# A change to a kernel

A Trainium2 kernel in Tile. Each change is traced through the code before it is run; then its result is given, and at the end why.

## The inputs

From the reference program:

~~~python
D_MODEL = 1024
BATCH = 1
SEQ = 512
DEPTH = 2
GRID_W = 64
CTX_LEN = 256
HEAD_DIM = 64
N_HEADS_A = 8
N_KV_A = 2
N_HEADS_B = 8
N_HEADS_C = 8
N_KV_C = 2
MIX_WIDTH = HEAD_DIM * (N_HEADS_A + N_HEADS_B + N_HEADS_C)
Q_BLOCK = 128
NB_ROWS = 8
NB_COLS = 16
WINDOW = 128
ROPE_THETA = 10000.0
EPS = 1e-6
IN_SIZES = (
    N_HEADS_A * HEAD_DIM, N_KV_A * HEAD_DIM, N_KV_A * HEAD_DIM,
    N_HEADS_B * HEAD_DIM, N_HEADS_B * HEAD_DIM, N_HEADS_B * HEAD_DIM,
    N_HEADS_C * HEAD_DIM, N_KV_C * HEAD_DIM, N_KV_C * HEAD_DIM,
    MIX_WIDTH,
)
IN_WIDTH = sum(IN_SIZES)
kernel_name = "hybrid_parallel_groups_flow_backbone"
_drawn_inputs = setup_inputs
def setup_inputs(seed: int = 0) -> dict:
    key = jax.random.key(seed)
    ks = jax.random.split(key, 14)
    f32 = jnp.float32
    n_rel = (2 * NB_ROWS - 1, 2 * NB_COLS - 1)
    return {
        "x": jax.random.normal(ks[0], (BATCH, SEQ, D_MODEL), f32),
        "c": jax.random.normal(ks[1], (BATCH, D_MODEL), f32),
        "ctx": jax.random.normal(ks[2], (BATCH, CTX_LEN, D_MODEL), f32),
        "c_ctx": jax.random.normal(ks[3], (D_MODEL,), f32),
        "norm_w": 1.0 + 0.05 * jax.random.normal(ks[4], (DEPTH, D_MODEL), f32),
        "ada_w": jax.random.normal(ks[5], (DEPTH, D_MODEL, 3 * D_MODEL), f32) * D_MODEL ** -0.5,
        "ada_b": 0.02 * jax.random.normal(ks[6], (DEPTH, 3 * D_MODEL), f32),
        "w_in": jax.random.normal(ks[7], (DEPTH, D_MODEL, IN_WIDTH), f32) * D_MODEL ** -0.5,
        "w_out": jax.random.normal(ks[8], (DEPTH, MIX_WIDTH, D_MODEL), f32) * MIX_WIDTH ** -0.5,
        "q_norm_a": 1.0 + 0.05 * jax.random.normal(ks[9], (DEPTH, HEAD_DIM), f32),
        "k_norm_a": 1.0 + 0.05 * jax.random.normal(ks[10], (DEPTH, HEAD_DIM), f32),
        "rpb_b": 0.1 * jax.random.normal(ks[11], (DEPTH, N_HEADS_B) + n_rel, f32),
        "sink_c": 0.5 * jax.random.normal(ks[12], (DEPTH, N_HEADS_C), f32),
        "final_norm_w": 1.0 + 0.05 * jax.random.normal(ks[13], (D_MODEL,), f32),
    }
def setup_inputs(seed=0):
    import zlib
    import numpy as np
    out = dict(_drawn_inputs(seed))
    spreads = {}
    factors = {'norm_w': 2.723,
     'ada_b': 2.702,
     'q_norm_a': 8.0,
     'k_norm_a': 8.0,
     'rpb_b': 8.0,
     'sink_c': 64.0}
    for name, (base, spread) in spreads.items():
        noise = np.random.default_rng([zlib.crc32(name.encode()), seed]).standard_normal(out[name].shape)
        drawn = base * np.exp(spread * noise) if base else spread * noise
        out[name] = __import__('jax').numpy.asarray(drawn.astype(out[name].dtype))
    for name, factor in factors.items():
        out[name] = (out[name] * factor).astype(out[name].dtype)
    return out
~~~

## The kernel

This version passes the check below. Parts that the changes do not touch are left out, as marked.

~~~python
from contextlib import ExitStack
import numpy as np
import concourse.bacc as bacc
import concourse.bass as bass
import concourse.tile as tile
from concourse import mybir
from concourse.bass_utils import run_bass_kernel_spmd
from concourse.masks import make_identity
F32 = mybir.dt.float32
F32R = mybir.dt.float32r
AF = mybir.ActivationFunctionType
OP = mybir.AluOpType
AX = mybir.AxisListType
PSUM = bass.MemoryType.PSUM
D = 1024
KT = 8
NT = 512
NCX = 256
NA = NT + NCX
HD = 64
FT = 12
EPS = 1e-6
NEG = -1.0e30
RPB = 8 * 15 * 31
RPAD = 32
FT_ORDER = (0, 1, 2, 3, 8, 9, 10, 11, 4, 5, 6, 7)
PLAN = [[("kv", 0), ("c", 0)], [("v", 0), ("c", 1)], [("c", 2)], [("g", 0), ("c", 3)], [("b", 0)], [("b", 1)],
        [("v", 1), ("b", 2)], [("b", 3), ("g", 1)]]
KEEP = 3
RSPAN = 7 * 31 + 48
CFG = dict(hp=600, hpf=600, pj=2, T=2, O=1, P=6, qt=5, kt=3, vt=4, gt=4, wh=5, ws=3, pt=3, bm=2, tA=1, OT=1, u=1, tl=1, ab="pj", tR=1, map={}, ada=2, h0=300, h1=1000, a0=9, H=2, hr=0, cp="A", cv="A", w0="D", w1=("D", "D"), w2=(("D", "D"), ("D", "D")), hb="D", ws_="P")
WT_A_KV, WT_A, WT_BV, WT_BG = 0, 1, 5, 7
WF_BQ, WF_BK, WF_CQ, WF_CK, WF_CV, WF_CG = 0, 4, 8, 12, 13, 14
SM_C, SM_NW, SM_AB, SM_FW = 0, 16, 32, 80
SM_N = 88
BC_QN, BC_KN, BC_SINK = 0, 128, 256
BC_N = 272
EN = dict(qdk="D", q0="D", q1="P", q2="P", q3="P", cqlo="P", cklo="P", ckcp="D", cr0="P", cr1="P", cr2="P", sq="D", spl="DP", fin="P", tab="P")
def body(tc, xT, small, bcast, rpb, adaw, wt, wf, wo, trigA, trigC, mskB, mskC, outT):
    nc = tc.nc
    es = ExitStack()
    const = es.enter_context(tc.tile_pool(name="const", bufs=1))
    wpool = es.enter_context(tc.tile_pool(name="w", bufs=CFG["wh"]))
    hpool = es.enter_context(tc.tile_pool(name="h", bufs=16))
    qkv = es.enter_context(tc.tile_pool(name="qkv", bufs=1))
    dram = es.enter_context(tc.tile_pool(name="dram", bufs=1, space=bass.MemoryType.DRAM))
    ps = es.enter_context(tc.tile_pool(name="ps", bufs=1, space=PSUM))
    ident = const.tile([128, 128], F32)
    make_identity(nc, ident)
    identr = const.tile([128, 128], F32R)
    nc.vector.tensor_copy(identr, ident)
    sm = const.tile([128, SM_N], F32)
    nc.sync.dma_start(sm, small)
    bc = const.tile([128, BC_N], F32)
    nc.sync.dma_start(bc, bass.AP(tensor=bcast.tensor, offset=bcast.offset, ap=[[0, 128], [1, BC_N]]))
    ones = const.tile([128, 2], F32)
    nc.vector.memset(ones, 1.0)
    mhalf = const.tile([128, 8], F32)
    nc.vector.memset(mhalf, -0.5)
    onesw = const.tile([128, 64], F32)
    nc.vector.memset(onesw, 1.0)
    negsink = const.tile([128, 16], F32)
    nc.vector.tensor_scalar(negsink, bc[:, BC_SINK:BC_SINK + 16], -1.0, None, op0=OP.mult)
    def pj():
        return ps.tile([128, 512], F32, name="pj", bufs=CFG["pj"])
    Sbig = ps.tile([128, 1536], F32)
    def psT():
        return ps.tile([128, 512], F32, name="T", bufs=CFG["T"])
    def after(inst, name):
        tc.add_manual_dep(inst.ins, name, mybir.DependencyInfo(mybir.DependencyClass.NoSync,
                                                               mybir.DependencyReason.DATA), reason="bank")
    Obig = ps.tile([128, 512], F32)
    opv = {"half": 0}
    def psO():
        return Obig
    def half_O():
        opv["half"] ^= 1
        return Obig[:, 256 * opv["half"]:256 * opv["half"] + 256]
    silu_c = const.tile([128, KT, 2], F32)
    th_c = const.tile([128, KT, 2], F32)
    cT = sm[:, SM_C:SM_C + 16].rearrange("p (k s) -> p k s", s=2)
    nc.scalar.activation(th_c, cT, AF.Tanh, scale=0.5)
    nc.vector.scalar_tensor_tensor(silu_c, th_c, 1.0, cT, op0=OP.add, op1=OP.mult)
    nc.vector.tensor_scalar(silu_c, silu_c, 0.5, None, op0=OP.mult)
    modT = {(l, t): const.tile([128, KT, 2], F32, name=f"mod{l}_{t}") for l in range(2) for t in range(3)}
    ADA = [((0, 1, j), (0, 0, j)) for j in range(KT)] + [((0, 2, j), (0, 2, j + 1)) for j in range(0, KT, 2)]
    ADA += [((1, 1, j), (1, 0, j)) for j in range(KT)] + [((1, 2, j), (1, 2, j + 1)) for j in range(0, KT, 2)]
    def ada_load(k, pool, tag, bufs):
        sts = []
        for half in range(2):
            st = pool.tile([128, 4, 256], F32, name="ada", tag=tag, bufs=bufs)
            nc.sync.dma_start(st, adaw[k, half])
            sts.append(st)
        return sts
    def ada(k, sts, bank):
        pm = bank()
        nc.vector.memset(pm[:, 0:256], 0.0)
        for half, st in enumerate(sts):
# ... lines 99 to 101 left out
        sb = wpool.tile([128, 256], F32, name="adasb", bufs=1)
# ... lines 103 to 105 left out
        for i, (l, third, j) in enumerate(ADA[k]):
            m = modT[l, third][:, j, :]
            nc.vector.tensor_reduce(m, pm[:, 256 + i * 128:384 + i * 128].rearrange("p (g q) -> p q g", g=4)[:, 0:2, :],
                                    axis=AX.X, op=OP.add)
            if third == 1:
                nc.vector.tensor_scalar(m, m, abw[:, l, 0, j:j + 1], abw[:, l, 1, j:j + 1], op0=OP.mult, op1=OP.add)
            else:
                c = SM_AB + l * 24 + third * 8 + j
                nc.vector.tensor_scalar(m, m, sm[:, c:c + 1], None, op0=OP.add)
    abw = const.tile([128, 2, 2, KT], F32)
    for l in range(2):
        nw = sm[:, SM_NW + l * 8:SM_NW + l * 8 + 8]
        nc.vector.tensor_copy(abw[:, l, 0, :], nw)
        nc.vector.scalar_tensor_tensor(abw[:, l, 1, :], sm[:, SM_AB + l * 24 + 8:SM_AB + l * 24 + 16], 1.0, nw,
                                       op0=OP.add, op1=OP.mult)
    wlo = {"n": 0, "by": CFG["w0"]}
    def split(src, shape):
        hi = wpool.tile([128, 512], F32R, name="wh")
        lo = wpool.tile([128, 512], F32R, name="wl")
        nc.scalar.activation(hi, src, AF.Copy)
        wlo["n"] += 1
        eng = nc.vector if wlo["by"][wlo["n"] % len(wlo["by"])] == "D" else nc.gpsimd
        eng.tensor_sub(lo, src, hi.bitcast(F32))
        a, b = shape
        return hi.rearrange("p (a b) -> p a b", a=a), lo.rearrange("p (a b) -> p a b", a=a)
    def load_w1(dram_ap, i, shape):
        st = wpool.tile([128, 512], F32, name="ws", bufs=CFG["ws"])
        nc.sync.dma_start(st, dram_ap[:, i * 512:(i + 1) * 512])
        return split(st, shape)
    def load_w(dram_ap, shape):
        return [load_w1(dram_ap, i, shape) for i in range(2)]
    def load_wf(l, s):
        return load_w(wf[l, s], (4, 128))
    def load_wt(l, s):
        return load_w(wt[l, s, 0], (2, 256)) + load_w(wt[l, s, 1], (2, 256))
    hh, hl = {}, {}
    turn = {}
    def en(kind):
        turn[kind] = turn.get(kind, -1) + 1
        return nc.vector if EN[kind][turn[kind] % len(EN[kind])] == "D" else nc.gpsimd
    def cols(h, c0, n):
        return h[0][:, c0:c0 + n] if c0 < NT else h[1][:, c0 - NT:c0 - NT + n]
    def new_h():
        return (hpool.tile([128, NT], F32R, name="hL"), hpool.tile([128, NCX], F32R, name="hC"))
    def proj_f(l, s, need_ctx, bank, done):
        w = load_wf(l, s)
        for c0, n in ((0, NT), (NT, NCX)):
# ... lines 153 to 166 left out
    def proj_t(l, s, tiles, bank, done):
        banks = early.pop((l, s), None)
        w = None if banks else load_wt(l, s)
        for t2 in range(0, tiles, 2):
            p = banks.pop(0) if banks else bank()
            for t in range(0 if w is None else 2):
                i = 0
                c0 = (t2 + t) * 128
                for kt in range(KT):
                    wh, wl = w[kt // 2]
                    r = kt % 2
                    for a, b in ((hh, wh), (hh, wl), (hl, wh)):
                        nc.tensor.matmul(p[:, t * 256:(t + 1) * 256], cols(a[kt], c0, 128), b[:, r, :],
                                         start=(i == 0), stop=(i == 23))
                        i += 1
                    yield 3 * 256 / 2400
            with tc.high_priority(offset=CFG["hp"]):
                done(p[:, 0:512].rearrange("p (t c) -> p t c", t=2), t2)
    def add_sq(sums, x, kt, n, pool, bank=psO):
        sq = pool.tile([128, NT], F32, name="sq", bufs=3)
        nc.scalar.activation(sq[:, 0:n], x, AF.Square)
        if kt == 0:
            sums.append(sq)
            return
        en("sq").tensor_add(sums[0][:, 0:n], sums[0][:, 0:n], sq[:, 0:n])
        if kt == KT - 1:
            pss = bank()
            for t in range(n // 128):
                nc.tensor.matmul(pss[:, 2 * t:2 * t + 2], sums[0][:, t * 128:(t + 1) * 128], ones,
                                 start=(t == 0), stop=True, skip_group_check=True)
            sums.append(pss)
    def rstd_rows(pss, n, pool, out):
        k = n // 128
        rstd = pool.tile([128, 4], F32, name="rstd", bufs=2)
        nc.vector.tensor_scalar(rstd[:, 0:k], pss[:, 0:2 * k].rearrange("p (t s) -> p t s", s=2)[:, :, 0],
                                1.0 / D, EPS, op0=OP.mult, op1=OP.add)
        nc.gpsimd.tensor_tensor(rstd[:, 0:k], rstd[:, 0:k], mhalf[:, 0:k], op=OP.pow)
        for t in range(k):
            nc.tensor.transpose(out[:, t * 128:(t + 1) * 128], rstd[:, t:t + 1].to_broadcast([128, 128]), ident)
        return out
    xsrc = {0: [xT[kt * 128:(kt + 1) * 128, :] for kt in range(KT)]}
    SETS = ((0, NT), (NT, NA))
    with tc.tile_pool(name="p0", bufs=1, reuse_waits="tile") as p0:
        xs = {}
        rb = {}
        def load_x(s):
            c0, c1 = SETS[s]
            for kt in range(KT):
                x = p0.tile([128, c1 - c0], F32, name=f"x{s}", bufs=8)
                nc.sync.dma_start(x, xT[kt * 128:(kt + 1) * 128, c0:c1])
                xs[s, kt] = x
        def norm_x(s):
            n = SETS[s][1] - SETS[s][0]
            sums = []
            for kt in range(KT):
                add_sq(sums, xs[s, kt], kt, n, p0, lambda: Obig[:, s * 8:])
            r = p0.tile([128, n], F32, name=f"rb{s}")
            nc.scalar.activation(r, rstd_rows(sums[1], n, p0, Sbig[:, s * 512:s * 512 + n])[:, 0:n], AF.Copy)
            rb[s] = r
        def make_h(kt, s):
            A, B = [modT[0, t][:, kt, s:s + 1] for t in (1, 0)]
            n = SETS[s][1] - SETS[s][0]
            x = xs[s, kt]
            nc.vector.scalar_tensor_tensor(x, x, A, rb[s], op0=OP.mult, op1=OP.mult)
            nc.scalar.activation(hh[kt][s], x, AF.Identity, bias=B)
            if kt % 2 == s:
                nc.vector.scalar_tensor_tensor(hl[kt][s], x, B, hh[kt][s].bitcast(F32), op0=OP.add, op1=OP.subtract)
            else:
                nc.gpsimd.tensor_scalar(x, x, B, None, op0=OP.add)
                nc.gpsimd.tensor_sub(hl[kt][s], x, hh[kt][s].bitcast(F32))
        load_x(0)
        sts = {0: ada_load(0, p0, "ada", CFG["a0"])}
# ... lines 239 to 244 left out
        for kt in range(KT):
# ... lines 246 to 272 left out
    def newQ():
        return qkv.tile([128, NA], F32R, name="qt", bufs=CFG["qt"])
    def newK():
        return qkv.tile([128, 2, NA], F32R, name="kt", bufs=CFG["kt"])
    def newV():
        return qkv.tile([128, 6, 2, 2, 64], F32R, name="vt", bufs=CFG["vt"])
    def new_u(j):
        if j in (7, 8):
            t = newK()
            return [[(0, t[:, x])] for x in range(2)]
        if j == 9:
            t = qkv.tile([128, 2, NA], F32R, name="ut", tag="vt", bufs=CFG["vt"])
            return [[(0, t[:, x])] for x in range(2)]
        if j == 10:
            return [[(0, newQ())] for x in range(2)]
        return [[(0, a), (NT, b)] for a, b in (new_h(), new_h())]
    def split_u(t, uf, n, k):
        for (c0, hi), (_, lo) in zip(*t):
            c1 = min(n, c0 + hi.shape[-1])
            if c0 < n:
                nc.scalar.activation(hi[:, 0:c1 - c0], uf[:, c0:c1], AF.Copy)
                en("spl").tensor_sub(lo[:, 0:c1 - c0], uf[:, c0:c1], hi[:, 0:c1 - c0].bitcast(F32))
    def reload(l, j, pool):
        n = NT if l else NA
        ft = FT_ORDER[j]
        uf = pool.tile([128, NA], F32, name="uf", tag="gt", bufs=CFG["gt"])
        t = new_u(j)
        nc.sync.dma_start(uf[:, 0:n], udram[l, ft][:, 0:n])
        split_u(t, uf, n, j)
        ua[0][ft], ua[1][ft] = t
    def ucols(t, c0, n):
        b, tile_ = [x for x in t if x[0] <= c0][-1]
        return tile_[:, c0 - b:c0 - b + n]
    def load_wo(l, d):
        w = {}
        for i in (0, 2, 1):
            st = wpool.tile([128, 512], F32, name="ws", bufs=CFG["ws"])
            nc.sync.dma_start(st, wo[l, d, i])
            w[i] = split(st, (4, 128))
        return w
    def out_mm(p, w, ft, c0, n):
        wh, wl = w[ft // 4]
        r = ft % 4
        for i, (a, b) in enumerate(((wh, 0), (wh, 1), (wl, 0))):
            nc.tensor.matmul(p[:, 0:n], a[:, r, :], ucols(ua[b][ft], c0, n), start=(ft == FT_ORDER[0] and i == 0),
                             stop=(ft == FT_ORDER[-1] and i == 2))
    heads = {}
    out_banks = [pj, pj, lambda: Sbig[:, 0:512], psT, psT]
    def head(l, pool):
        n = NT
        for j in range(FT - KEEP):
            reload(l, j, pool)
        for d in range(CFG["H"]):
            w = load_wo(l, d)
            p = out_banks[d]()
            for j in range(FT - 1):
                while FT_ORDER[j] not in ua[0]:
                    yield 0.5
                out_mm(p, w, FT_ORDER[j], 0, n)
                yield 3 * n / 2400
            heads[d] = p, w
    for l in range(2):
        last = l == 1
        with tc.tile_pool(name=f"p1_{l}", bufs=1, reuse_waits="tile") as p1:
            mixers(tc, nc, l, last, p1, ps, const, dict(locals()))
        with tc.tile_pool(name=f"p2_{l}", bufs=1, reuse_waits="tile") as p2:
            gate = modT[l, 2]
            for si, (c0, c1) in enumerate(((0, NT),) if last else SETS):
                n = c1 - c0
                s = 0 if last else si
                wlo["by"] = CFG["w2"][l][si]
                pss = []
                xs = []
                for d in range(KT):
                    xr = p2.tile([128, NT], F32, name="xr", bufs=3)
                    nc.sync.dma_start(xr[:, 0:n], xsrc[l][d][:, c0:c1])
                    if si == 0 and d in heads:
                        p, w = heads.pop(d)
                        fts = FT_ORDER[-1:]
                    else:
                        w = load_wo(l, d)
                        p = out_banks[d % len(out_banks)]()
                        fts = FT_ORDER
                    for ft in fts:
                        out_mm(p, w, ft, c0, n)
                    x = p2.tile([128, n], F32, name=f"xn{si}", bufs=8)
                    nc.vector.scalar_tensor_tensor(x, p[:, 0:n], gate[:, d, s:s + 1], xr[:, 0:n],
                                                   op0=OP.mult, op1=OP.add)
                    add_sq(pss, x, d, n, p2)
                    if last:
                        nc.scalar.activation(x, x, AF.Copy, scale=sm[:, SM_FW + d:SM_FW + d + 1])
                    else:
                        if s == 0:
                            xd = dram.tile([128, NT], F32, name=f"x1_{d}")
                            nc.scalar.dma_start(xd, x)
                            xsrc.setdefault(1, []).append(xd)
                        z = p2.tile([128, n], F32, name=f"z{si}", bufs=8)
                        nc.scalar.activation(z, x, AF.Copy, scale=modT[1, 1][:, d, s:s + 1])
                        x = z
                    xs.append(x)
                rb = rstd_rows(pss[1], n, p2, psT())
                for kt in range(KT):
                    y = xs[kt]
                    nc.vector.tensor_mul(y, y, rb[:, 0:n])
                    if last:
                        (nc.scalar if kt % 2 else nc.sync).dma_start(outT[kt * 128:(kt + 1) * 128, c0:c1], y)
                        continue
                    if s == 0:
                        hh[kt], hl[kt] = [None, None], [None, None]
                    for h in (hh, hl):
                        h[kt][s] = hpool.tile([128, n], F32R, name="hC" if s else "hL")
                    B = modT[1, 0][:, kt, s:s + 1]
                    nc.scalar.activation(hh[kt][s], y[:, 0:n], AF.Identity, bias=B)
                    if CFG["hb"][kt % len(CFG["hb"])] == "P":
                        hf = p2.tile([128, NT], F32, name="hf", bufs=2)
                        nc.gpsimd.tensor_scalar(hf[:, 0:n], y[:, 0:n], B, None, op0=OP.add)
                        nc.gpsimd.tensor_sub(hl[kt][s], hf[:, 0:n], hh[kt][s].bitcast(F32))
                    else:
                        nc.vector.scalar_tensor_tensor(hl[kt][s], y[:, 0:n], B, hh[kt][s].bitcast(F32),
                                                       op0=OP.add, op1=OP.subtract)
    es.close()
def mixers(tc, nc, l, last, p1, ps, const, env):
    g_ = env
    en, tabk = g_["en"], g_["tabk"]
    (pj, Sbig, psT, psO, half_O, opv, after, ADA, wlo, proj_f, proj_t, ada, ada_load, ident, identr, bc, onesw, mhalf, negsink, udram, dram, hpool, rpb,
     trigA, trigC, mskB, mskC) = [g_[k] for k in (
         "pj", "Sbig", "psT", "psO", "half_O", "opv", "after", "ADA", "wlo", "proj_f", "proj_t", "ada", "ada_load", "ident", "identr", "bc", "onesw", "mhalf",
         "negsink", "udram", "dram", "hpool", "rpb", "trigA", "trigC", "mskB", "mskC")]
    nq = 4 if last else 6
    ncol = nq * 128
    need_cq = not last
    def slot(name, dt=F32):
        tag = CFG["map"].get(name, name)
        return p1.tile([128, NA], dt, name=name, tag=tag, bufs=CFG[tag])
    newQ, newK, newV = [g_[k] for k in ("newQ", "newK", "newV")]
    def newG():
        return slot("gt")
    turns = {}
    def copy(out, src, kind):
        n = turns[kind] = turns.get(kind, -1) + 1
        if CFG[kind][n % len(CFG[kind])] == "A":
            nc.scalar.activation(out, src, AF.Copy)
        else:
            nc.vector.tensor_copy(out, src)
    tabs = {}
    def tables_a(l, j):
        base = slot("P").rearrange("p (c t f) -> p c t f", c=2, f=64)
        nc.sync.dma_start(base, trigA)
        nw = p1.tile([128, 64], F32, name="nw", bufs=1)
# ... lines 422 to 424 left out
        for c in range(2):
            if j:
                t = tabk[c] = const.tile([128, 6, 64], F32, name=f"tabk{c}", bufs=1)
            else:
                t = p1.tile([128, 6, 64], F32, name=f"tabq{c}", tag=f"tab{c}", bufs=1)
# ... lines 430 to 432 left out
    def rope_a(p, t2, tabs, e):
        src = p[:, :, 0:128].rearrange("p t (h f) -> p t h f", h=2)
        if e is nc.gpsimd:
            qs = p1.tile([128, 4, 64], F32, name="qs", bufs=2)
            nc.scalar.activation(qs.rearrange("p (t h) f -> p t h f", t=2), src, AF.Copy)
            src = qs.rearrange("p (t h) f -> p t h f", t=2)
        sq = p1.tile([128, 4, 64], F32, name="tA", bufs=CFG["tA"])
        t1 = p1.tile([128, 4, 64], F32, name="tC", bufs=1)
        t2_ = p1.tile([128, 4, 64], F32, name="tB", bufs=CFG["tA"])
# ... lines 442 to 449 left out
        ss = p1.tile([128, 4], F32, name="ssA", bufs=2)
        nc.vector.tensor_reduce(ss, sq, axis=AX.X, op=OP.add)
# ... lines 452 to 457 left out
    def a_kv(bank):
        kd = [newK() for _ in range(2)]
        V = newV()
        def done(p, t2):
            r = rope_a(p, t2, tabk, nc.vector)
            next(r)
            v_copy(V, p[:, :, 128:256], t2)
            t1 = next(r)
            for t in range(2):
                qd = p1.tile([128, 2, 2, 2, 64], F32R, name="qd", bufs=2)
                src = t1[:, 2 * t:2 * t + 2, None, :].to_broadcast([128, 2, 2, 64])
                nc.scalar.activation(qd[:, :, 0], src, AF.Copy)
                en("qdk").tensor_sub(qd[:, :, 1], src, qd[:, :, 0].bitcast(F32))
                T = psT()
                for h in range(2):
                    for x in range(2):
                        nc.tensor.transpose(T[:, (2 * h + x) * 128:(2 * h + x + 1) * 128].bitcast(F32R),
                                            qd[:, h, x].rearrange("p d f -> p (d f)"), identr)
                for h in range(2):
                    nc.scalar.activation(kd[h][:, :, (t2 + t) * 128:(t2 + t + 1) * 128],
                                         T[:, h * 256:(h + 1) * 256].rearrange("p (x c) -> p x c", x=2), AF.Copy)
        yield from proj_t(l, WT_A_KV, 6, bank, done)
        return kd, V
    def v_copy(V, src, t2):
        src = src.rearrange("p t (h f) -> p t h f", h=2)
        hi = V[:, t2:t2 + 2, :, 0, :]
        copy(hi, src, "cv")
        nc.vector.tensor_sub(V[:, t2:t2 + 2, :, 1, :], src, hi.bitcast(F32))
    def g_silu(G, p, t2, off=128):
        src = p[:, :, off:off + 128]
        th = p1.tile([128, 2, 128], F32, name="th", bufs=1)
        nc.scalar.activation(th, src, AF.Tanh, scale=0.5)
        nc.vector.scalar_tensor_tensor(G[:, t2 * 128:(t2 + 2) * 128].rearrange("p (t c) -> p t c", t=2), th, 1.0,
                                       src, op0=OP.add, op1=OP.mult)
    def a_pair(i, bank):
        Q = [newQ() for _ in range(2)]
        G = newG()
        def done(p, t2):
            e = en(f"q{i}")
            r = rope_a(p, t2, tabs, e)
            next(r)
            g_silu(G, p, t2)
            t1 = next(r)
            qd = p1.tile([128, 4, 128], F32R, name="qd", bufs=2)
            nc.scalar.activation(qd[:, :, 0:64], t1, AF.Copy)
            e.tensor_sub(qd[:, :, 64:128], t1, qd[:, :, 0:64].bitcast(F32))
            T = psT()
            for t in range(2):
                for h in range(2):
                    nc.tensor.transpose(T[:, (2 * h + t) * 128:(2 * h + t + 1) * 128].bitcast(F32R),
                                        qd[:, 2 * t + h], identr)
            for h in range(2):
                nc.scalar.activation(Q[h][:, t2 * 128:(t2 + 2) * 128], T[:, h * 256:(h + 1) * 256], AF.Copy)
        yield from proj_t(l, WT_A + i, nq, bank, done)
        return Q, G
    def b_qk(i, bank):
        Q = [newQ() for _ in range(2)]
        def done_q(p, c0, n):
            for h in range(2):
                o, x = 64 * h, 64 * (1 - h)
                nc.scalar.activation(Q[h][o:o + 64, c0:c0 + n], p[o:o + 64], AF.Copy, scale=0.125)
                nc.vector.scalar_tensor_tensor(Q[h][x:x + 64, c0:c0 + n], p[o:o + 64], 0.125,
                                               Q[h][o:o + 64, c0:c0 + n].bitcast(F32),
                                               op0=OP.mult, op1=OP.subtract)
        yield from proj_f(l, WF_BQ + i, need_cq, bank, done_q)
        K = [newK() for _ in range(2)]
        def done_k(p, c0, n):
            for h in range(2):
                o, x = 64 * h, 64 * (1 - h)
                k = K[h]
                nc.scalar.activation(k[o:o + 64, 0, c0:c0 + n], p[o:o + 64], AF.Copy)
                nc.vector.tensor_sub(k[o:o + 64, 1, c0:c0 + n], p[o:o + 64], k[o:o + 64, 0, c0:c0 + n].bitcast(F32))
                nc.vector.tensor_copy(k[x:x + 64, :, c0:c0 + n], k[o:o + 64, :, c0:c0 + n].bitcast(F32))
        yield from proj_f(l, WF_BK + i, True, bank, done_k)
        return Q, K
    def b_v(m, bank):
        V = [newV() for _ in range(2)]
        def done(p, t2):
            for x in range(2):
                v_copy(V[x], p[:, :, x * 128:x * 128 + 128], t2)
        yield from proj_t(l, WT_BV + m, 6, bank, done)
        return V
    def b_g(m, bank):
        G = [newG() for _ in range(2)]
        def done(p, t2):
            for x in range(2):
                g_silu(G[x], p, t2, x * 128)
        yield from proj_t(l, WT_BG + m, nq, bank, done)
        return G
    def tables_c():
        for c in range(2):
            t = p1.tile([128, NT], F32, name=f"tabx{c}", tag=f"tab{c}", bufs=1)
            nc.sync.dma_start(t, trigC[c])
            tabs["C", c] = t
    def rowmajor(ap):
        return ap.rearrange("p (r c) -> p c r", r=8)
    def colmajor(ap):
        return ap.rearrange("p (c r) -> p c r", r=8)
    def rope_c(s, scale, need_ctx, bank):
        q = p1.tile([128, NT], F32, name="tA", bufs=CFG["tA"])
        r = slot("tR")
        def done(p, c0, n):
            if c0:
                nc.scalar.activation(r[:, NT:NA], p, AF.Copy, scale=scale)
            else:
                nc.scalar.activation(rowmajor(q), colmajor(p), AF.Copy, scale=scale)
        yield from proj_f(l, s, need_ctx, bank, done)
        sw = p1.tile([128, NT], F32, name="tB", bufs=CFG["tA"])
# ... lines 566 to 571 left out
    def c_q(i, bank):
        r = yield from rope_c(WF_CQ + i, 0.125, need_cq, bank)
        Q = [newQ() for _ in range(2)]
        for h in range(2):
            o, x = 64 * h, 64 * (1 - h)
            nc.scalar.activation(Q[h][o:o + 64, 0:ncol], r[o:o + 64, 0:ncol], AF.Copy)
            en("cqlo").tensor_sub(Q[h][x:x + 64, 0:ncol], r[o:o + 64, 0:ncol], Q[h][o:o + 64, 0:ncol].bitcast(F32))
        return Q
    def c_kv(bank):
        r = yield from rope_c(WF_CK, 1.0, True, bank)
        K = [newK() for _ in range(2)]
# ... lines 583 to 589 left out
        def done(p, c0, n):
            if c0:
                nc.scalar.activation(v[:, NT:NA], p, AF.Copy)
            else:
                nc.scalar.activation(rowmajor(v[:, 0:NT]), colmajor(p), AF.Copy)
        yield from proj_f(l, WF_CV, True, bank, done)
        V = newV()
        for t2 in range(0, 6, 2):
            T = psT()
# ... lines 599 to 602 left out
    def c_g(i, bank):
        G = newG()
        def done(p, c0, n):
            th = p1.tile([128, NT], F32, name="th", bufs=1)
            nc.scalar.activation(th[:, 0:n], p, AF.Tanh, scale=0.5)
            nc.vector.scalar_tensor_tensor(G[:, c0:c0 + n], th[:, 0:n], 1.0, p, op0=OP.add, op1=OP.mult)
        yield from proj_f(l, WF_CG + i, need_cq, bank, done)
        return G
    def c_pair(i, bank):
        Q = yield from c_q(i, bank)
        G = yield from c_g(i, bank)
        return Q, G
    def newP():
        return slot("P")
    def pt_copy(T, n):
        hi = p1.tile([128, 512], F32R, name="pth", bufs=CFG["pt"])
        lo = p1.tile([128, 512], F32R, name="ptl", bufs=CFG["pt"])
        copy(hi[:, 0:n], T[:, 0:n], "cp")
        nc.vector.tensor_sub(lo[:, 0:n], T[:, 0:n], hi[:, 0:n].bitcast(F32))
        return hi, lo
    def pv(O, v, pt, o, c0, n, first, final):
        for x in range(2):
            a = nc.tensor.matmul(O[:, c0:c0 + n], v, pt[x][:, o:o + n], start=first and x == 0,
                                 stop=final and x == 1, skip_group_check=True)
            if first and x == 0 and "last" in opv:
                after(a, opv["last"])
            if final and x == 1:
                opv["last"] = a.ins.name
    def o_out(O, OT, h, c0, n):
        tmp = p1.tile([64, 512], F32, name="otmp", bufs=1)
        nc.scalar.activation(tmp[:, 0:n], O[64:128, 0:n], AF.Copy)
        nc.vector.tensor_add(OT[64 * h:64 * h + 64, c0:c0 + n], O[0:64, 0:n], tmp[:, 0:n])
    class Unit:
        def __init__(self, c, h, K, v, sink=None, bm=None, tiles=()):
            self.c, self.h, self.Q, self.K, self.v, self.sink, self.bm, self.tiles = \
                c, h, c["Q"][h], K, v, sink, bm, tiles
        def stat(self, name, i, n=1):
            if name not in self.c:
                self.c[name] = p1.tile([128, 12], F32, name=name, bufs=2)
            return self.c[name][:, self.h * 6 + i:self.h * 6 + i + n]
        def OT(self):
            if "OT" not in self.c:
                self.c["OT"] = slot("OT")
            return self.c["OT"]
    class CtxUnit(Unit):
        def scores(self):
            S = Sbig[:, 0:512]
# ... lines 650 to 664 left out
        def values(self):
            T = psT()
# ... lines 667 to 672 left out
            O = half_O()
# ... lines 674 to 677 left out
    class GlobalUnit(Unit):
        def scores(self):
# ... lines 680 to 687 left out
            for i in self.tiles:
                S = Sbig[:, 768 * (i % 2):768 * (i % 2) + 768]
                nm = self.stat("negm", i)
                nc.vector.tensor_reduce(nm, S, axis=AX.X, op=OP.max, negate=True)
                P = newP()
# ... lines 693 to 695 left out
        def values(self):
            O = half_O()
            for k2 in range(0, 6, 2):
                T = psT()
# ... lines 700 to 710 left out
    KS = [(0, 1), (0, 1, 2), (1, 2, 3), (2, 3)]
    class BandUnit(Unit):
        def scores(self):
            self.P, self.pos = {}, {}
            place = {1: (128, 128, 512), 2: (768, 1024, 768), 0: (0, 0, 256), 3: (1024, 1280, 1024)}
            for pair in ((1, 2), (0, 3)):
# ... lines 717 to 727 left out
                for i in pair:
# ... lines 729 to 732 left out
                    P = newP()
# ... lines 734 to 743 left out
        def values(self):
            O = psO()
            for n, kb in enumerate((4, 5, 0, 1, 2, 3)):
                qs = [i for i in range(4) if kb in self.pos[i]]
                T = psT()
# ... lines 749 to 757 left out
    def units(kind, i, Q, K, V, G, extra):
        c = dict(kind=kind, i=i, Q=Q, G=G)
        out = []
        for h in range(2):
            if kind == "B":
                vh, k, sink = h, K[h], None
                box = []
                def bm(h=h, box=box):
                    if not box:
                        box.append(extra(2 * i + h))
                    return box[0]
# ... lines 769 to 782 left out
    def finish(c):
        kind, i, G, OT, sums, negm = [c[k] for k in ("kind", "i", "G", "OT", "sums", "negm")]
        if callable(G):
            G = G()
        if kind == "C":
            ex = p1.tile([128, 12], F32, name="ex", bufs=2)
# ... lines 789 to 792 left out
        rec = p1.tile([128, 2, 6], F32, name="rec", bufs=2)
        nc.vector.reciprocal(rec[:, :, 0:nq], sums.rearrange("p (h t) -> p h t", h=2)[:, :, 0:nq])
        if kind == "C":
            R = slot("tR")
        else:
            R = G
        R = R.rearrange("p (t h f) -> p t h f", h=2, f=64)
        u = slot("u")
        ft = {"A": 0, "B": 4, "C": 8}[kind] + i
# ... lines 802 to 805 left out
        for c0, n in ((0, 4), (4, nq - 4)):
            if not n:
                continue
            T = psT()
# ... lines 810 to 822 left out
        if ft in FT_ORDER[-KEEP:]:
# ... lines 824 to 826 left out
        else:
            d = dram.tile([128, NA], F32, name=f"u{l}_{ft}")
# ... lines 829 to 831 left out
    def chain(gens):
        for g in gens:
            yield from g
    def attend(pair):
        if pair is not None:
            c, us = pair
            for n, un in enumerate(us):
                sc = un.scores()
                yield from zipped(chain(pend), sc)
                pend.clear()
                pend.append(un.values())
            pend.append(finish(c))
# ... lines 844 to 879 left out
    def bias_b():
        def make(h):
            w = p1.tile([128, RSPAN], F32, name="wr", bufs=1)
# ... lines 883 to 885 left out
            BM = p1.tile([128, 1408], F32, name="bm", bufs=CFG["bm"])
            nc.sync.dma_start(BM, mskB)
            def fill(o, n, col):
                src = bass.AP(tensor=w.tensor, offset=w.offset + 264 - col, ap=[w.ap[0], [-1, n // 8], [-31, 8]])
                b = BM[:, o:o + n].rearrange("p (c r) -> p c r", r=8)
                nc.gpsimd.tensor_add(b, src, b)
            fill(0, 256, 16)
            fill(1152, 256, 0)
            fill(512, 384, 0)
            def bm(i):
                return BM[:, (0, 512, 256, 896)[i]:(512, 1152, 896, 1408)[i]]
            return bm
        return make
    def bias_c():
        m = p1.tile([128, 896], F32, name="msk", tag="bm", bufs=CFG["bm"])
        nc.sync.dma_start(m, mskC)
        def bm(i):
            return m[:, (384, 256, 0, 0)[i]:(896, 896, 640, 512)[i]]
        return bm
    ada_jobs = list(range(KT, len(ADA))) if l == 0 else []
    ada_next = []
    def ada_pre():
        if ada_jobs:
            job = ada_jobs.pop(0)
            ada_next.append((job, ada_load(job, p1, "bm", CFG["bm"])))
# ... lines 911 to 928 left out
    def one_ada():
        job, sts = ada_next.pop(0)
        ada(job, sts, {"T": psT, "pj": pj, "O": psO}[CFG["ab"]])
        ada_pre()
    TA = {"A": 16.5, "B": 12.5, "C": 12.5, None: 1.0}
    TC = 0.0 if last else 2.7
    tq = 5.3 if last else 7.8
    prev = None
    def step(gen, t, bank=pj):
        return weave(attend(prev) if prev else None, TA[prev[0]["kind"] if prev else None] + TC, gen, t)
    wlo["by"] = CFG["w1"][l]
# ... lines 940 to 942 left out
    def sbank():
        k = next(thirds)
        return Sbig[:, k * 512:(k + 1) * 512]
    if l == 0:
        tables_a(0, 1)
    KA, VA = step(a_kv(pj), 15.7)
    tables_a(l, 0)
    for i in range(4):
# ... lines 951 to 953 left out
        Q, G = step(with_ada(a_pair(i, pj), t) if i else a_pair(i, sbank), t)
# ... lines 955 to 961 left out
    def c_first():
        kvc.extend((yield from c_kv(pj)))
    made = {}
    time = dict(kv=15.7, c=2 * tq, b=7.8 + tq, v=15.7, g=15.7 * nq / 6)
    make = dict(kv=lambda i: c_first(), c=lambda i: c_pair(i, pj), b=lambda i: b_qk(i, pj),
                v=lambda i: b_v(i, pj), g=lambda i: b_g(i, pj))
    def work(items):
        for k, i in items:
            made[k, i] = yield from make[k](i)
    def work_step(items, n_ada=0):
        t = sum(time[k] for k, i in items)
        gen = work(items)
        step(with_ada(gen, t) if n_ada else gen, t)
    bmb = bias_b()
    n = 0
    for items in PLAN:
        work_step(items, CFG["ada"] if n < 5 else 0)
        n += 1
        if n <= 4:
            Q, G = made["c", n - 1]
            prev = units("C", n - 1, Q, kvc[0], kvc[1], G, bmc)
        else:
            i = n - 5
            Q, K = made["b", i]
            prev = units("B", i, Q, K, made["v", i // 2][i % 2],
                         lambda i=i: made["g", i // 2][i % 2], bmb)
    def rest():
        yield from attend(prev)
        yield from chain(pend)
    def urgent(gen):
        while True:
            with tc.high_priority(offset=CFG["hr"]):
                try:
                    x = next(gen)
                except StopIteration:
                    return
            yield x
# ... lines 999 to 1013 left out
def constants():
    f32 = np.float32
    freq = np.power(f32(10000.0), -np.arange(16, dtype=f32) / f32(16)).astype(f32)
    def trig(rows, cols):
        ang = np.concatenate([rows[:, None].astype(f32) * freq, cols[:, None].astype(f32) * freq], -1).astype(f32)
        return np.cos(ang).astype(f32), np.sin(ang).astype(f32)
    n = np.arange(512)
    cos, sin = trig(n % 8, n // 8)
    tA = np.zeros((2, 768, 64), f32)
# ... lines 1023 to 1025 left out
    tA = np.ascontiguousarray(tA.reshape(2, 6, 128, 64).transpose(2, 0, 1, 3))
# ... lines 1027 to 1033 left out
    mC[:, 512:640] = np.where(j[None] <= p[:, None], 0, NEG)
    def mb(qt, kts):
        qc = 16 * qt + p // 8
        cs = np.clip(qc - 8, 0, 48)
        kc = np.concatenate([16 * k + j // 8 for k in kts])
        ok = (kc[None] >= cs[:, None]) & (kc[None] < cs[:, None] + 16)
        return np.where(ok, 0, NEG).astype(f32)
# ... lines 1041 to 1043 left out
def kernel(x, c, ctx, c_ctx, norm_w, ada_w, ada_b, w_in, w_out, q_norm_a, k_norm_a, rpb_b, sink_c, final_norm_w):
# ... lines 1045 to 1064 left out
    wo = np.ascontiguousarray(w_out.reshape(2, 3, 4, 128, 8, 128).transpose(0, 4, 1, 3, 2, 5)).reshape(
        2, 8, 3, 128, 512)
    tA, tC, mB, mC = constants()
    a = ada_w.reshape(2, 2, 4, 128, 3, 8, 128)
    pair = [np.stack([a[l, ..., 1, :, :], a[l, ..., 0, :, :]], -2) for l in range(2)]
    gate = [a[l, ..., 2, :, :].reshape(2, 4, 128, 4, 2, 128) for l in range(2)]
# ... lines 1071 to 1076 left out
    aps = [nc.dram_tensor(f"{n}_dram", a.shape, mybir.dt.from_np(a.dtype), kind="ExternalInput").ap()
           for n, a in ins.items()]
    out = nc.dram_tensor("out_0_dram", (D, NT), F32, kind="ExternalOutput").ap()
    with tile.TileContext(nc, schedule_with_timeline_sim=bool(CFG["tl"])) as tc:
# ... lines 1081 to 1085 left out
~~~

## The check

Each version is built for the chip and then run in the instruction-level simulator with its race detector on. The run must end, and the outputs must be finite and agree with the reference within bounds. A version can fail by a data race, a semaphore race, a deadlock, NaN or inf, wrong values, a read of memory that it has not written, or a refusal by the build. The simulator fills memory that was never written with NaN and refuses most reads of bytes that still belong to an earlier tile. Tile gives a tile its slot at its first write; tiles of one tag take their slots in the order in which the code first writes them, while other ready work may be reordered; a deadlock over slots is found when the kernel is built.

## Change 1, to the kernel above

~~~diff
--- before.py
+++ after.py
@@ -27,8 +27,10 @@
 PLAN = [[("kv", 0), ("c", 0)], [("v", 0), ("c", 1)], [("c", 2)], [("g", 0), ("c", 3)], [("b", 0)], [("b", 1)],
         [("v", 1), ("b", 2)], [("b", 3), ("g", 1)]]
 KEEP = 3
+OUT_ORDER = [(0, 0), (1, 0)] + [(d, s) for d in (2, 3, 4, 5) for s in (0, 1)]
+OUT_ORDER += [(6, 0), (7, 0), (7, 1), (6, 1), (0, 1), (1, 1)]
 RSPAN = 7 * 31 + 48
-CFG = dict(hp=600, hpf=600, pj=2, T=2, O=1, P=6, qt=5, kt=3, vt=4, gt=4, wh=5, ws=3, pt=3, bm=2, tA=1, OT=1, u=1, tl=1, ab="pj", tR=1, map={}, ada=2, h0=300, h1=1000, a0=9, H=2, hr=0, cp="A", cv="A", w0="D", w1=("D", "D"), w2=(("D", "D"), ("D", "D")), hb="D", ws_="P")
+CFG = dict(hp=600, hpf=600, pj=2, T=2, O=1, P=6, qt=5, kt=3, vt=4, gt=4, wh=5, ws=3, pt=3, bm=2, tA=1, OT=1, u=1, tl=1, ab="pj", tR=1, map={}, ada=2, h0=300, h1=1000, a0=9, H=2, hr=0, cp="A", cv="A", w0="D", w1=("D", "D"), w2="D", wo=9, ws_="P")
 WT_A_KV, WT_A, WT_BV, WT_BG = 0, 1, 5, 7
 WF_BQ, WF_BK, WF_CQ, WF_CK, WF_CV, WF_CG = 0, 4, 8, 12, 13, 14
 SM_C, SM_NW, SM_AB, SM_FW = 0, 16, 32, 80
@@ -119,9 +121,9 @@
         nc.vector.scalar_tensor_tensor(abw[:, l, 1, :], sm[:, SM_AB + l * 24 + 8:SM_AB + l * 24 + 16], 1.0, nw,
                                        op0=OP.add, op1=OP.mult)
     wlo = {"n": 0, "by": CFG["w0"]}
-    def split(src, shape):
-        hi = wpool.tile([128, 512], F32R, name="wh")
-        lo = wpool.tile([128, 512], F32R, name="wl")
+    def split(src, shape, pool=wpool, bufs=CFG["wh"]):
+        hi = pool.tile([128, 512], F32R, name="wh", bufs=bufs)
+        lo = pool.tile([128, 512], F32R, name="wl", bufs=bufs)
         nc.scalar.activation(hi, src, AF.Copy)
         wlo["n"] += 1
         eng = nc.vector if wlo["by"][wlo["n"] % len(wlo["by"])] == "D" else nc.gpsimd
@@ -182,23 +184,20 @@
                     yield 3 * 256 / 2400
             with tc.high_priority(offset=CFG["hp"]):
                 done(p[:, 0:512].rearrange("p (t c) -> p t c", t=2), t2)
-    def add_sq(sums, x, kt, n, pool, bank=psO):
+    def add_sq(sums, x, n, pool, c0=0, room=NT):
         sq = pool.tile([128, NT], F32, name="sq", bufs=3)
-        nc.scalar.activation(sq[:, 0:n], x, AF.Square)
-        if kt == 0:
+        nc.scalar.activation(sq[:, c0:c0 + n], x, AF.Square)
+        if not sums:
             sums.append(sq)
             return
-        en("sq").tensor_add(sums[0][:, 0:n], sums[0][:, 0:n], sq[:, 0:n])
-        if kt == KT - 1:
-            pss = bank()
-            for t in range(n // 128):
-                nc.tensor.matmul(pss[:, 2 * t:2 * t + 2], sums[0][:, t * 128:(t + 1) * 128], ones,
-                                 start=(t == 0), stop=True, skip_group_check=True)
-            sums.append(pss)
-    def rstd_rows(pss, n, pool, out):
+        en("sq").tensor_add(sums[0][:, c0:c0 + n], sums[0][:, c0:c0 + n], sq[:, c0:c0 + n])
+    def rstd_rows(sums, c0, n, pool, bank, out):
         k = n // 128
+        for t in range(k):
+            nc.tensor.matmul(bank[:, 2 * t:2 * t + 2], sums[0][:, c0 + t * 128:c0 + (t + 1) * 128], ones,
+                             start=(t == 0), stop=True, skip_group_check=True)
         rstd = pool.tile([128, 4], F32, name="rstd", bufs=2)
-        nc.vector.tensor_scalar(rstd[:, 0:k], pss[:, 0:2 * k].rearrange("p (t s) -> p t s", s=2)[:, :, 0],
+        nc.vector.tensor_scalar(rstd[:, 0:k], bank[:, 0:2 * k].rearrange("p (t s) -> p t s", s=2)[:, :, 0],
                                 1.0 / D, EPS, op0=OP.mult, op1=OP.add)
         nc.gpsimd.tensor_tensor(rstd[:, 0:k], rstd[:, 0:k], mhalf[:, 0:k], op=OP.pow)
         for t in range(k):
@@ -219,9 +218,10 @@
             n = SETS[s][1] - SETS[s][0]
             sums = []
             for kt in range(KT):
-                add_sq(sums, xs[s, kt], kt, n, p0, lambda: Obig[:, s * 8:])
+                add_sq(sums, xs[s, kt], n, p0)
             r = p0.tile([128, n], F32, name=f"rb{s}")
-            nc.scalar.activation(r, rstd_rows(sums[1], n, p0, Sbig[:, s * 512:s * 512 + n])[:, 0:n], AF.Copy)
+            out = rstd_rows(sums, 0, n, p0, Obig[:, s * 8:s * 8 + 8], Sbig[:, s * 512:s * 512 + n])
+            nc.scalar.activation(r, out[:, 0:n], AF.Copy)
             rb[s] = r
         def make_h(kt, s):
             A, B = [modT[0, t][:, kt, s:s + 1] for t in (1, 0)]
@@ -303,12 +303,12 @@
     def ucols(t, c0, n):
         b, tile_ = [x for x in t if x[0] <= c0][-1]
         return tile_[:, c0 - b:c0 - b + n]
-    def load_wo(l, d):
+    def load_wo(l, d, *room):
         w = {}
         for i in (0, 2, 1):
             st = wpool.tile([128, 512], F32, name="ws", bufs=CFG["ws"])
             nc.sync.dma_start(st, wo[l, d, i])
-            w[i] = split(st, (4, 128))
+            w[i] = split(st, (4, 128), *room)
         return w
     def out_mm(p, w, ft, c0, n):
         wh, wl = w[ft // 4]
@@ -337,59 +337,69 @@
             mixers(tc, nc, l, last, p1, ps, const, dict(locals()))
         with tc.tile_pool(name=f"p2_{l}", bufs=1, reuse_waits="tile") as p2:
             gate = modT[l, 2]
-            for si, (c0, c1) in enumerate(((0, NT),) if last else SETS):
-                n = c1 - c0
-                s = 0 if last else si
-                wlo["by"] = CFG["w2"][l][si]
-                pss = []
-                xs = []
-                for d in range(KT):
-                    xr = p2.tile([128, NT], F32, name="xr", bufs=3)
-                    nc.sync.dma_start(xr[:, 0:n], xsrc[l][d][:, c0:c1])
-                    if si == 0 and d in heads:
-                        p, w = heads.pop(d)
-                        fts = FT_ORDER[-1:]
-                    else:
-                        w = load_wo(l, d)
-                        p = out_banks[d % len(out_banks)]()
-                        fts = FT_ORDER
-                    for ft in fts:
-                        out_mm(p, w, ft, c0, n)
-                    x = p2.tile([128, n], F32, name=f"xn{si}", bufs=8)
-                    nc.vector.scalar_tensor_tensor(x, p[:, 0:n], gate[:, d, s:s + 1], xr[:, 0:n],
-                                                   op0=OP.mult, op1=OP.add)
-                    add_sq(pss, x, d, n, p2)
-                    if last:
-                        nc.scalar.activation(x, x, AF.Copy, scale=sm[:, SM_FW + d:SM_FW + d + 1])
-                    else:
-                        if s == 0:
-                            xd = dram.tile([128, NT], F32, name=f"x1_{d}")
-                            nc.scalar.dma_start(xd, x)
-                            xsrc.setdefault(1, []).append(xd)
-                        z = p2.tile([128, n], F32, name=f"z{si}", bufs=8)
-                        nc.scalar.activation(z, x, AF.Copy, scale=modT[1, 1][:, d, s:s + 1])
-                        x = z
-                    xs.append(x)
-                rb = rstd_rows(pss[1], n, p2, psT())
+            wlo["by"] = CFG["w2"]
+            sums = [[], []]
+            xs, ws = {}, {}
+            def block(d, s, c0, n, full):
+                xr = p2.tile([128, NT], F32, name="xr", bufs=3)
+                nc.sync.dma_start(xr[:, 0:n], xsrc[l][d][:, SETS[s][0] + c0:SETS[s][0] + c0 + n])
+                fts = FT_ORDER
+                if s == 0 and d in heads:
+                    p, ws[d] = heads.pop(d)
+                    fts = FT_ORDER[-1:]
+                else:
+                    if d not in ws:
+                        ws[d] = load_wo(l, d, p2, CFG["wo"])
+                    p = out_banks[next(turn_out) % len(out_banks)]()
+                for ft in fts:
+                    out_mm(p, ws[d], ft, SETS[s][0] + c0, n)
+                if c0 == 0:
+                    xs[s, d] = p2.tile([128, full], F32, name=f"xn{s}", bufs=8 if last else 3)
+                x = xs[s, d][:, c0:c0 + n]
+                nc.vector.scalar_tensor_tensor(x, p[:, 0:n], gate[:, d, s:s + 1], xr[:, 0:n],
+                                               op0=OP.mult, op1=OP.add)
+                add_sq(sums[s], x, n, p2, c0)
+                if last:
+                    nc.scalar.activation(x, x, AF.Copy, scale=sm[:, SM_FW + d:SM_FW + d + 1])
+                    return
+                if s == 0:
+                    xd = dram.tile([128, NT], F32, name=f"x1_{d}")
+                    nc.scalar.dma_start(xd, x)
+                    xsrc.setdefault(1, {})[d] = xd
+                z = p2.tile([128, n], F32, name=f"z{s}", bufs=8)
+                nc.scalar.activation(z, x, AF.Copy, scale=modT[1, 1][:, d, s:s + 1])
+                xs[s, d] = z
+            def normed(s, c0, n):
+                rb = rstd_rows(sums[s], c0, n, p2, psO(), psT())
                 for kt in range(KT):
-                    y = xs[kt]
+                    y = xs[s, kt][:, c0:c0 + n]
                     nc.vector.tensor_mul(y, y, rb[:, 0:n])
                     if last:
-                        (nc.scalar if kt % 2 else nc.sync).dma_start(outT[kt * 128:(kt + 1) * 128, c0:c1], y)
+                        (nc.scalar if kt % 2 else nc.sync).dma_start(outT[kt * 128:(kt + 1) * 128, c0:c0 + n], y)
                         continue
                     if s == 0:
                         hh[kt], hl[kt] = [None, None], [None, None]
                     for h in (hh, hl):
                         h[kt][s] = hpool.tile([128, n], F32R, name="hC" if s else "hL")
                     B = modT[1, 0][:, kt, s:s + 1]
-                    nc.scalar.activation(hh[kt][s], y[:, 0:n], AF.Identity, bias=B)
-                    if CFG["hb"][kt % len(CFG["hb"])] == "P":
-                        hf = p2.tile([128, NT], F32, name="hf", bufs=2)
-                        nc.gpsimd.tensor_scalar(hf[:, 0:n], y[:, 0:n], B, None, op0=OP.add)
-                        nc.gpsimd.tensor_sub(hl[kt][s], hf[:, 0:n], hh[kt][s].bitcast(F32))
-                    else:
-                        nc.vector.scalar_tensor_tensor(hl[kt][s], y[:, 0:n], B, hh[kt][s].bitcast(F32),
-                                                       op0=OP.add, op1=OP.subtract)
+                    nc.scalar.activation(hh[kt][s], y, AF.Identity, bias=B)
+                    nc.vector.scalar_tensor_tensor(hl[kt][s], y, B, hh[kt][s].bitcast(F32),
+                                                   op0=OP.add, op1=OP.subtract)
+            turn_out = iter(range(100))
+            for _ in heads:
+                next(turn_out)
+            if last:
+                for d in range(KT - 1):
+                    block(d, 0, 0, NT, NT)
+                for c0 in (0, 256):
+                    block(KT - 1, 0, c0, 256, NT)
+                    normed(0, c0, 256)
+            else:
+                for d, s in OUT_ORDER:
+                    block(d, s, 0, SETS[s][1] - SETS[s][0], SETS[s][1] - SETS[s][0])
+                    if (d, s) == (KT - 1, 0):
+                        normed(0, 0, NT)
+                normed(1, 0, NCX)
     es.close()
 def mixers(tc, nc, l, last, p1, ps, const, env):
     g_ = env
~~~

### Trace

1. The diff, in order.
- Constants: `OUT_ORDER` is new, `w2="D"`, `wo=9`, and `hb` is dropped.
- `split` and `load_wo` take a pool and a count. The tags are `wh`/`wl`, default 5 in `wpool`, 9 each in `p2`.
- `add_sq` loses its matmul. `rstd_rows` gains it, with a bank argument and `c0`.
- `norm_x` uses `Obig[:, s*8:s*8+8]` and `Sbig`.
- The output phase becomes `block`/`normed`. Weights are kept in `ws[d]` for both token sets, `xn` has 3 buffers in layer 0, banks rotate by `turn_out`, and `xsrc[1]` becomes a dict.
- The last layer splits d=7 into two column halves.

2. `OUT_ORDER` coverage. The pairs are (0,0),(1,0), then (2,0),(2,1) up to (5,0),(5,1), then (6,0),(7,0),(7,1),(6,1),(0,1),(1,1). That is 16 pairs, each once. `normed(0,...)` runs after (7,0), when all eight s=0 blocks have been coded. `normed(1,...)` runs after (1,1). Complete.

3. Is `rstd_rows` sound in `norm_x`? For s=0, k=4 matmuls write columns 0:8 of `Obig`. For s=1, k=2 write columns 8:12. The first has `start=True`, which clears the bank's written bits; the others write fresh columns and overwrite. Nothing accumulates across matmuls, so a clear by the other set leaves finished data intact. The Trainium skill's PSUM page says the bits are cleared and the data stays. Closed.

4. Does the last layer's split read the right data? For d=7, c0=0 allocates `xs[0,7]` with 512 columns and writes 0:256. `add_sq` adds to sums columns 0:256. `normed(0,0,256)` reads `sums[0][:, 0:256]` and y columns 0:256. The second trip writes 256:512, then normalises them. `ws[7]` is loaded once and used twice. `xsrc[1][d]` is keyed by d, and all eight keys are set in layer 0 by s=0 blocks. `xr` slices at `SETS[0][0] + c0`. No fault here.

5. New operands. `bank[:, 0:2*k]` is read by VectorE from PSUM, and `pow` on gpsimd reads SBUF. `normed` multiplies SBUF y by a PSUM `rb` on VectorE, one PSUM input. All are legal.

6. Space, since `p2` grows. Layer 0 `p2` per partition: xr 6144, xn0 6144, xn1 3072, sq 6144, z0 16384, z1 8192, wh+wl 9·2·2048 = 36864, rstd 32, total 82976. The printed `p1` tags: P 18432, gt 12288, bm 11264, pth/ptl 12288, tR/OT/u 9216, tab 4096, tA 2048, tB 2048, tC 1024, th 2048, qd 4096, otmp 2048, qs 2048, wr 1060, nw 256, total 84260. The two pools live one after the other over the same outer pools, so `p2` stays under what `p1` already fits. Closed.

7. Weight lifetimes in the head. `head` calls `load_wo(l, d)` with no room, so `split` takes `wpool` with `bufs=5`. With `H=2`, first writes in tag `wh` are: #1 d0 i0, #2 d0 i2, #3 d0 i1, #4 d1 i0, #5 d1 i2, #6 d1 i1. `wl` is the same. The sixth needs one of five slots released. Formerly the output phase used `p, w = heads.pop(d)` with `FT_ORDER[-1:]` = 7, hence only w[1]. d0 i0 was last read inside the head (ft 0..3), so #6 could follow it.

8. Now `p, ws[d] = heads.pop(d)` keeps all three, and (0,1) runs `for ft in fts: out_mm(p, ws[d], ...)` over all twelve fts. Therefore #1, #2 and #3 have last readers in block (0,1), and #4, #5 in block (1,1). None of the five can be released before (0,1)'s matmuls. Tile #6 cannot be written until then.

9. Question: could (0,1) be hoisted ahead, freeing a slot? #6 feeds head d=1 at ft 4, 5, 6 and block (1,0) at ft 7. So `heads[1]`'s bank, xn0 of (1,0) and its term in `sums[0]` wait for #6. The bank turns start at 2 after two heads: (2,0)=2, (2,1)=3, (3,0)=4, ..., (6,1)=13, (0,1)=14. 14 % 5 = 4, a `psT` tile, tag `T`. Before it in code, `normed(0, 0, NT)` takes a `psT()` tile, and same-tag first writes follow code order. That tile is written by transposes of rstd, which comes from `sums[0]`, which contains (1,0)'s square. So (0,1) waits for `normed(0)`, which waits for (1,0), which waits for #6, which waits for (0,1). The loop closes without relying on PE queue order.

10. Does another route break it? The (2,0) evacuation writes xn0, which must follow (1,0)'s xn0 in that tag. This also holds `Sbig` and stalls turn 7. It only adds to the blockage.

11. The call of `head` stands in left-out lines. If layer 0 had no heads, all weights would come from `p2` with 9 per tag. `ws[0]`, `ws[1]` and `ws[6]` would hold 9 at (7,0), all read later. `ws[7]` then needs a release at (6,1), (0,1) or (1,1). Without heads the turns start at 0: (7,0) is the 12th block (turn 11), (7,1) 12, (6,1) 13, (0,1) 14, (1,1) 15.

12. Checking that case: turn 13 % 5 = 3 and 14 % 5 = 4 are `T` tiles, behind `normed(0)`'s tile, which needs (7,0). (1,1) at turn 15 is a `pj` tile. Its tag's previous turns are 10 and 11, and turn 11 is (7,0) itself, whose first write needs `ws[7]`. That is a loop too. With heads present, 2..7 need at most `ws[6]` and `ws[7]` together, so `p2`'s 9 suffice there and the fault is the `wpool` one.

13. Weighing. Values, new operands, space and PSUM flags close. The slot count for weights kept to the end does not: six live `wh` tiles in five slots, with a cycle through `normed(0)`'s `T` tile. It holds on every schedule, and the build finds it before any run. The forecast is a deadlock over slots.

Verdict before the run: it deadlocks (chance of passing: 4 in 100).

### Result

The version deadlocked.

~~~text
DeadlockException: Deadlock detected!
Tile wh_7549 (needed by I-7551, InstActivation from kernel.py::127) is waiting for a slot of tag 'wh' (without tag= or offset=, a tile's tag is its name) of pool 'w' (bufs=5); all of that tag's slots are held by wh_7350, wh_7356, wh_7362, wh_7537, wh_7543.
Tile xr_7963 (needed by I-7964, InstDMACopy from kernel.py::345) is waiting for a slot of tag 'xr' (without tag= or offset=, a tile's tag is its name) of pool 'p2_0' (bufs=3); all of that tag's slots are held by xr_7773, xr_7787, xr_7897.
Tile pj_8029 (needed by I-8030, InstMatmult from kernel.py::317) is waiting for a slot of tag 'pj' (without tag= or offset=, a tile's tag is its name) of pool 'ps' (bufs=2); all of that tag's slots are held by pj_7553, pj_7965.
Tile wh_8302 (needed by I-8304, InstActivation from kernel.py::127) is waiting for a slot of tag 'wh' (without tag= or offset=, a tile's tag is its name) of pool 'p2_0' (bufs=9); all of that tag's slots are held by wh_8013, wh_8019, wh_8025, wh_8124, wh_8130, wh_8136, wh_8236, wh_8242, wh_8248.
Tile ws_8312 (needed by I-8313, InstDMACopy from kernel.py::310) is waiting for a slot of tag 'ws' (without tag= or offset=, a tile's tag is its name) of pool 'w' (bufs=3); all of that tag's slots are held by ws_7547, ws_8300, ws_8306.
Tile T_8188 (needed by I-8189, InstMatmult from kernel.py::317) is waiting for a slot of tag 'T' (without tag= or offset=, a tile's tag is its name) of pool 'ps' (bufs=2); all of that tag's slots are held by T_7917, T_8140.
If the tiles on a line above must be live at the same time, raise bufs= for their tag or give some of them another tag.
  line 1090, in kernel: with tile.TileContext(nc, schedule_with_timeline_sim=bool(CFG["tl"])) as tc:
~~~

## Trying a fix

Steps 7 to 9 found it: `wh_7549` is the sixth head weight, and the five slots of pool `w` stay held through `ws[d]` for blocks (0,1) and (1,1). Those two blocks must load their own copies from `p2`; a sixth wh/wl pair would cost 4096 bytes beside `p1`.

~~~diff
--- before.py
+++ after.py
@@ -346,12 +346,13 @@
                 fts = FT_ORDER
                 if s == 0 and d in heads:
-                    p, ws[d] = heads.pop(d)
+                    p, w = heads.pop(d)
                     fts = FT_ORDER[-1:]
                 else:
                     if d not in ws:
                         ws[d] = load_wo(l, d, p2, CFG["wo"])
+                    w = ws[d]
                     p = out_banks[next(turn_out) % len(out_banks)]()
                 for ft in fts:
-                    out_mm(p, ws[d], ft, SETS[s][0] + c0, n)
+                    out_mm(p, w, ft, SETS[s][0] + c0, n)
                 if c0 == 0:
                     xs[s, d] = p2.tile([128, full], F32, name=f"xn{s}", bufs=8 if last else 3)
~~~

Head weights again end with their s=0 block, so the sixth tile can follow d=0's first. In `p2`, `ws[6]`, `ws[7]` and the reloaded `ws[0]` fill exactly nine slots, and `ws[1]` follows the coded release of an earlier set. `sq` holds two sums plus one rotating tile, and `hL` is free once all s=0 blocks are done. No pool grows. The remaining risk is a fault in the new output phase that the deadlock hid. Chance of passing: 88 in 100.

The patched version passed the check.

The patched version passes; it was not run on a chip. The run confirms that releasing the head weights after their s=0 blocks cures the fault and that no second deadlock lay behind it. The patch gives up sharing the weights of d=0 and d=1 between both token sets in layer 0. The "must" in "must load their own copies" is too strong: no run tested the six-slot choice or the room for it.

## Why change 1 failed

The rule, from the text of the check: a tile takes its slot at its first write, in code order within its tag. So, when all slots of the tag are held, it needs an earlier holder whose last use can run without it. Before the change, the output phase read only `w[1]` of each head's weights, through `FT_ORDER[-1:]`. The first tile of d=0 ended inside `head`, and its slot could go to the sixth.

On a chip. The build stops while the instructions are being ordered, so no program exists and nothing reaches a chip.

The trace in hindsight. Steps 7 to 9 decided it. The message bears out the six tiles against 5 slots; turn 14 for (0,1), with 14 % 5 = 4, follows from the printed code, and no line of the message shows that block's tile. The sums 82976 and 84260 of step 6 hold as additions. Its list of printed `p1` tags is not complete: it leaves out small ones such as `ssA`, `rec`, `ex` and `negm`. They only raise the total of `p1`, so its conclusion stands.

The call of `head` lies in left-out lines, as step 11 says. The waiting tile in pool `w` settles that doubt: heads exist in layer 0. The loop of step 12, for a kernel without heads, was not run, and the patched version shows nothing about it either way.

To carry over. When a change keeps tiles that an earlier phase allocated for a later reader, count the first writes of their tag in the pool they came from as well as in the new pool, and check whether the tile that waits for a slot feeds the work that must precede the last reader.
